# A change to a kernel

A Trainium2 kernel in Tile. Each change is traced through the code before it is run; then its result is given, and at the end why.

## The inputs

From the reference program:

~~~python
D_MODEL = 1024
BATCH = 1
SEQ = 256
DEPTH = 2
CHUNK = 64
Q_BLOCK = 128
N_MEM = 256
EPS = 1e-6
NEG_INF = -1e30
ROPE_THETA = 500000.0
RET_THETA = 10000.0
RET_HEADS = 4
RET_DK = 64
RET_DV = 128
MLA_HEADS = 8
MLA_Q_RANK = 256
MLA_KV_RANK = 128
MLA_NOPE = 64
MLA_ROPE = 32
MLA_DV = 64
DIFF_HEADS = 4
DIFF_HD = 64
DIFF_ROT = DIFF_HD // 4
N_BRANCH = 3
BRANCH_WIDTH = 512
CROSS_HEADS = 4
CROSS_HD = D_MODEL // CROSS_HEADS
D_FF = 2816
IN_SPLITS = (
    RET_HEADS * RET_DK,
    RET_HEADS * RET_DK,
    RET_HEADS * RET_DV,
    RET_HEADS * RET_DV,
    MLA_Q_RANK,
    MLA_KV_RANK + MLA_ROPE,
    2 * DIFF_HEADS * DIFF_HD,
    2 * DIFF_HEADS * DIFF_HD,
    2 * DIFF_HEADS * DIFF_HD,
    N_BRANCH * D_MODEL,
)
IN_WIDTH = sum(IN_SPLITS)
D_MIX = D_MODEL
SB_HEAD_DIM = 64
SB_HEADS = (D_MIX // 2) // SB_HEAD_DIM
SB_WIDTH = SB_HEADS * SB_HEAD_DIM
SB_BLOCK = 128
GLA_HEADS = 4
GLA_DV = (D_MIX // 2) // GLA_HEADS
GLA_DK = GLA_DV // 2
GLA_RANK = 16
N_GROUPS = 4
def setup_inputs(seed=0):
    out = dict(first_inputs(seed))
    for name, value in second_inputs(seed + 1).items():
        if name != "x":
            out[name + "_2"] = value
    return out
def setup_inputs(seed=0):
    import zlib
    import numpy as np
    out = dict(_drawn_inputs(seed))
    spreads = {}
    factors = {'mla_q_norm': 6.889,
     'mla_kv_norm': 3.339,
     'b_ada_2': 3.95,
     'norm_mix_2': 8.0,
     'norm_ffn_2': 8.0,
     'b_gk_2': 8.0,
     'q_gain_2': 8.0,
     'k_gain_2': 8.0,
     'gla_gain_2': 8.0,
     'b_router_grp_2': 8.0,
     'b_router_exp_2': 8.0}
    for name, (base, spread) in spreads.items():
        noise = np.random.default_rng([zlib.crc32(name.encode()), seed]).standard_normal(out[name].shape)
        drawn = base * np.exp(spread * noise) if base else spread * noise
        out[name] = __import__('jax').numpy.asarray(drawn.astype(out[name].dtype))
    for name, factor in factors.items():
        out[name] = (out[name] * factor).astype(out[name].dtype)
    return out
~~~

## The kernel

This version passes the check below. Parts that the changes do not touch are left out, as marked.

~~~python
import math
from collections import deque
from contextlib import ExitStack
import numpy as np
import concourse.bacc as bacc
import concourse.bass as bass
import concourse.tile as tile
from concourse import mybir
F32 = mybir.dt.float32
F32R = mybir.dt.float32r
BF16 = mybir.dt.bfloat16
I32 = mybir.dt.int32
AF = mybir.ActivationFunctionType
ALU = mybir.AluOpType
AX = mybir.AxisListType
PSUM = bass.MemoryType.PSUM
D = 1024
T = 256
DEPTH = 2
D_FF = 2816
NFB = D_FF // 256
EPS = 1e-6
NEG = -1e30
CHUNK = 64
MAGIC = 12582912.0
RET_H, MLA_H, DIFF_H, CROSS_H = 4, 8, 4, 4
ROPE_SETS = ((64, 10000.0), (32, 500000.0), (16, 500000.0))
# ... lines 28 to 33 stand in the diff
SEGMENTS = {"win_mla": [(i * 416, 416) for i in range(4)],
            "wq_b": [(k * 768 + h * 384, 384) for h in range(2) for k in range(2)],
            "wkv_b": [(h * 512, 512) for h in range(2)],
            "wlr": [(0, 128)], "w_ada": []}
def rope_inverse():
    parts = []
    for dim, theta in ROPE_SETS:
        a = np.arange(0, dim, 2, dtype=np.float32) / np.float32(dim)
        p = np.power(float(theta), a.astype(np.float64)).astype(np.float32)
        parts.append((np.float32(1.0) / p).astype(np.float32))
    return np.concatenate(parts)
def constants():
    i = np.arange(128)
    c = {}
    c["ident"] = np.eye(128, dtype=np.float32)
    c["invf"] = np.broadcast_to(rope_inverse(), (128, NROPE)).copy()
    h = np.arange(RET_H, dtype=np.float32)
    lg = np.log(1.0 - 2.0 ** (-5.0 - h)).astype(np.float32).astype(np.float64)
    dec = np.zeros((128, RET_H, 384), np.float64)
    for (m0, n0, n1, c0) in ((0, 0, 256, 0), (128, 128, 256, 256)):
        m = (m0 + i)[:, None, None]
        n = np.arange(n0, n1)[None, None, :]
        seen = (m // CHUNK) <= (n // CHUNK)
        dec[:, :, c0:c0 + n1 - n0] = np.where(seen, np.exp(lg[None, :, None] * np.abs(n - m)), 0.0)
    c["decay"] = (dec * 64 ** -0.5).astype(np.float32).reshape(128, RET_H * 384)
    mrow = np.zeros((1, 512), np.float32)
    mrow[0, :64] = 1.0
    mrow[0, 128 + 64:128 + 128] = NEG
    mrow[0, 128 + 320:128 + 384] = NEG
    c["mrow"] = mrow
    same = (i[:, None] // CHUNK) == (i[None, :] // CHUNK)
# ... lines 65 to 83 left out
def lay_out(x, mem, positions, ffn1_norms, ffn1_w13, ffn1_w2, mix_norms, w_in, mla_q_norm,
# ... lines 85 to 116 left out
    d["w_ada"], d["b_ada"], d["n_mix2"], d["n_ffn2"] = w_ada_2, b_ada_2, norm_mix_2, norm_ffn_2
# ... lines 118 to 133 left out
class Stream:
    def __init__(self, kern, keys):
        self.kern, self.keys = kern, list(keys)
        self.raws, self.done, self.ready = [], set(), deque()
        self.items = [(i, c0, n) for i, key in enumerate(self.keys)
                      for c0, n in SEGMENTS.get(key[0], [(j * 512, 512) for j in range(4)])]
        self.emitted = self.released = 0
        self.load()
    def load(self):
        k = self.kern
        while len(self.raws) < len(self.keys) and len(self.raws) - len(self.done) < k.raws:
            name, index, _ = self.keys[len(self.raws)]
            self.raws.append(k.load(k.a[name][index]))
    def pump(self, n=SPLITS):
        while n and self.emitted < min(len(self.items), self.released + SPLITS):
            i, c0, w = self.items[self.emitted]
            if i >= len(self.raws):
                return
            last = self.emitted + 1 == len(self.items) or self.items[self.emitted + 1][0] != i
            self.ready.append((i, self.kern.split(self.raws[i], c0, w, self.keys[i][2] and self.emitted % 2)))
            self.emitted += 1
            if last:
                self.done.add(i)
                self.load()
            n -= 1
    def take(self, name, index):
        self.pump()
        i, w = self.ready.popleft()
        assert self.keys[i][:2] == (name, index), (self.keys[i], name, index)
        return w
    def release(self):
# ... lines 165 to 172 stand in the diff
        self.ctx = self.ctx0 = ExitStack()
    def pool(self, name, bufs=1, **kw):
        return self.ctx.enter_context(self.tc.tile_pool(name=name, bufs=bufs, **kw))
    def bank(self, name):
        return self.mmp.tile([128, 512], F32, tag="mm", name=name)
    def mm(self, name="mm"):
        return [self.bank("%s%d" % (name, t)) for t in range(2)]
    def tp(self, name="tp"):
        return self.tpp.tile([128, 512], F32, tag="tp", name=name)
    def load(self, ap):
        n = ap.shape[-1]
        raw = self.rawp.tile([128, 2048], F32, tag="raw", name="raw")
        self.nc.sync.dma_start(raw[:, :n], ap)
        return raw
    def split(self, raw, c0, n, pool=False):
        nc = self.nc
        hi = self.hlp.tile([128, 512], F32R, tag="hi", name="hi")[:, :n]
        lo = self.hlp.tile([128, 512], F32R, tag="lo", name="lo")[:, :n]
        nc.scalar.activation(hi, raw[:, c0:c0 + n], AF.Copy)
        eng = nc.gpsimd if pool else nc.vector
        eng.tensor_tensor(out=lo, in0=raw[:, c0:c0 + n], in1=hi.bitcast(F32), op=ALU.subtract)
        return hi, lo
    def hilo(self, hi, lo, src):
        self.nc.scalar.activation(hi, src, AF.Copy)
        self.nc.vector.tensor_sub(lo, src, hi.bitcast(F32))
    def mm3(self, out, x, w, start, stop):
        (xh, xl), (wh, wl) = x, w
        te = self.nc.tensor
        te.matmul(out, xh, wh, start=start, stop=False)
        te.matmul(out, xh, wl, start=False, stop=False)
        te.matmul(out, xl, wh, start=False, stop=stop)
    def spawn(self, gen, delay=0, queue=0):
        if not self.queues[queue]:
            self.ready[queue] = self.clock + delay
            self.queues[queue].append((gen, 0))
        else:
            self.queues[queue].append((gen, delay))
    def step(self, q):
        queue = self.queues[q]
        d = next(queue[0][0], None)
# ... lines 213 to 232 left out
                return
            for q in (1, 0):
                if self.queues[q]:
                    self.step(q)
        raise RuntimeError("tasks do not end")
    def dense(self, keys, kt, n, lhs, outs, mid=None):
        total = len(keys) * kt
        for i, key in enumerate(keys):
            for s in range(kt):
                k = i * kt + s
                w = self.st.take(*key)
                for t in range(2):
                    self.mm3(outs[t][:, :n], lhs(k, t), w, k == 0, k == total - 1)
                self.st.release()
                if mid and k in mid:
                    mid[k]()
                self.tick()
    def staggered(self, keys, lhs):
        outs = self.mm("first")
        parts = []
        te = self.nc.tensor
        def run(t):
            for k0 in (0, 4):
                if t == 0:
                    parts.extend(self.st.take(*keys[k0 // 4]) for _ in range(4))
                for k in range(k0, k0 + 4):
                    for i in range(2):
                        te.matmul(outs[t], lhs(k, t)[0], parts[k][i], start=(k == 0 and i == 0), stop=False)
                for k in range(k0, k0 + 4):
                    te.matmul(outs[t], lhs(k, t)[1], parts[k][0], start=False, stop=(k == 7))
                    if t == 1:
# ... lines 264 to 270 stand in the diff
        head = len(items) - tail
        for k, c in items[:head]:
            xs = [lhs(k, t) for t in range(2)]
            w = self.st.take(*keys[k // 2])
# ... lines 275 to 282 stand in the diff
        if closing:
            closing()
        parts = [(k, c, self.st.take(*keys[k // 2])) for k, c in items[head:]]
        for c in range(2):
            for k, cc, w in parts:
                if cc == c:
                    self.mm3(ys[0][c], xs[k, 0], w, k == 0, k == total - 1)
        def rest(n, pump=0):
            for k, c, w in parts[:n]:
                self.mm3(ys[1][c], xs[k, 1], w, k == 0, k == total - 1)
                self.st.release()
            del parts[:n]
            self.st.pump(pump)
        return ys, rest
    def rstd(self, out, ms, eps=EPS, mul=1.0):
        n = ms.shape[-1]
        tmp = self.small.tile([128, n], F32, tag="rs%d" % n, name="rs_tmp")
        if mul == 1.0:
            self.nc.vector.tensor_scalar_add(tmp, ms, eps)
        else:
            self.nc.vector.tensor_scalar(tmp, ms, mul, eps, op0=ALU.mult, op1=ALU.add)
        self.nc.gpsimd.tensor_tensor(out=out, in0=tmp, in1=self.mhalf[:, :n], op=ALU.pow)
    def gain(self, ap):
        g = self.gainp.tile([128, 1024], F32, tag="gain", name="gain")
        self.nc.sync.dma_start(g, ap.unsqueeze(0).to_broadcast([128, 1024]))
        return g
    def new_h(self):
        self.hfull = tuple(self.hp.tile([128, 2, 8, 128], F32R, tag=n, name=n) for n in ("hh", "hl"))
        return [tuple(z[:, t] for z in self.hfull) for t in range(2)]
    def to_fm_g(self, src, dst, nk):
        for k0 in range(0, nk, 4):
# ... lines 314 to 328 left out
    def rstd2(self, out, ms, eps=EPS):
        tmp = self.small.tile([128, 1], F32, tag="rs1", name="rs_tmp")
        self.nc.vector.tensor_scalar(tmp, ms[:, 0:1], ms[:, 1:2], eps, op0=ALU.add, op1=ALU.add)
        self.nc.gpsimd.tensor_tensor(out=out, in0=tmp, in1=self.mhalf[:, 0:1], op=ALU.pow)
    def A(self, name):
        return self.ap.tile([128, 2, 512], F32, tag="A", name=name)
    def A1(self, name):
        return self.A(name).rearrange("p a b -> p (a b)")
    def post_load(self, post):
        if post is None:
            return None
        if post[0] == "norm":
            return self.gain(post[1])
        return self.mod(*post[1:])
    def pre_load(self, pre):
        if pre is None:
            return None, lambda: None
        if pre[0] == "norm":
            return (self.gain(pre[1]), None), lambda: None
        g, sh, fix = self.mod_norm(*pre[1:])
        return (g, sh), fix
    def add_post(self, y, t, post, g, u, junk):
        nc, x = self.nc, self.x[t]
        if post[0] == "gate":
            for i, c in enumerate(HALF):
                nc.vector.tensor_mul(u[:, c], y[i], g[:, c])
            yield
            for i, c in enumerate(HALF):
                nc.vector.tensor_add(x[:, c], x[:, c], u[:, c])
            yield
            return
# ... lines 360 to 368 stand in the diff
        for c in HALF:
            nc.vector.scalar_tensor_tensor(x[:, c], u[:, c], rs, x[:, c], op0=ALU.mult, op1=ALU.add)
        yield
    def pre_norm(self, x, g, sh, junk, h):
        nc = self.nc
        ms = self.small.tile([128, 2], F32, tag="ms", name="ms")
        rs = self.small.tile([128, 1], F32, tag="r", name="rs")
        for i, c in enumerate(HALF):
            self.square_sum(ms[:, i:i + 1], x[:, c], D, junk[:, c])
            if sh is not None and i == 0:
                nc.vector.tensor_mul(h[:, c], x[:, c], g[:, c])
        self.rstd2(rs, ms)
        if sh is not None:
            nc.vector.tensor_mul(h[:, HALF[1]], x[:, HALF[1]], g[:, HALF[1]])
        for c in HALF:
            if sh is None:
                nc.vector.scalar_tensor_tensor(h[:, c], x[:, c], rs, g[:, c], op0=ALU.mult, op1=ALU.mult)
            else:
                nc.vector.scalar_tensor_tensor(h[:, c], h[:, c], rs, sh[:, c], op0=ALU.mult, op1=ALU.add)
    def boundary(self, ys, rest, post, gp, gn, first=None, filler=None, each=None):
        tiles = [(self.A1("u"), self.A1("h")) for t in range(2)]
        hT = self.new_h() if gn is not None and each is None else None
        posts = [self.add_post(ys[t], t, post, gp, *tiles[t]) if ys is not None else iter((0, 0)) for t in range(2)]
        def post_of(t):
            next(posts[t])
        def pre_of(t):
            if gn is not None:
                self.pre_norm(self.x[t], gn[0], gn[1], *tiles[t])
        def out_of(t):
            if gn is None:
                return None
            if each is not None:
                return each(t, tiles[t][1])
            self.to_fm(tiles[t][1], hT[t], 8)
            return hT[t]
        if filler is not None:
            post_of(0)
            post_of(1)
            filler([lambda: post_of(0), lambda: pre_of(0), lambda: post_of(1), lambda: pre_of(1),
                    lambda: out_of(0), lambda: out_of(1)])
            return hT
        rest = rest or (lambda n, pump=0: None)
        post_of(0)
        rest(1, 1)
        post_of(0)
        rest(1, 1)
        pre_of(0)
        rest(2, 2)
        rest(4)
        post_of(1)
        o0 = out_of(0)
        if first is None:
            post_of(1)
            pre_of(1)
            return [o0, out_of(1)]
        self.st.pump(2)
        post_of(1)
        outs, run = self.staggered(first, lambda k, t: (hT[t][0][:, k, :], hT[t][1][:, k, :]))
        run(0)
        pre_of(1)
# ... lines 429 to 438 stand in the diff
        if name in self.dbg:
            for t in range(2):
                self.nc.sync.dma_start(self.dbg[name][t * 128:(t + 1) * 128, :], self.x[t])
        if self.stop == name and not name.startswith("m"):
            self.close_splits()
        return self.stop == name
    def setup(self):
        nc, a = self.nc, self.a
        self.queues, self.ready, self.clock, self.flags = (deque(), deque()), [0, 0], 0.0, set()
        self.flip = 0
        self.cp = self.pool("const")
        self.xp = self.pool("xp")
        self.small = self.pool("small", bufs=4)
        self.ap = self.pool("ap", bufs=9)
        self.junkp = self.pool("junk", bufs=1)
        self.gainp = self.pool("gain", bufs=4)
        self.raws = 4
        self.rawp = self.pool("raw", bufs=self.raws)
        self.hp = self.pool("hp")
        self.mmp = self.pool("mmp", bufs=6, space=PSUM)
        self.tpp = self.pool("tpp", bufs=2, space=PSUM)
        cp = self.cp
        self.x = []
        for t in range(2):
            xt = self.xp.tile([128, D], F32, name="x%d" % t)
            nc.sync.dma_start(xt, a["x"][t * 128:(t + 1) * 128, :])
            self.x.append(xt)
        self.ident = cp.tile([128, 128], F32, name="ident")
        nc.sync.dma_start(self.ident, a["ident"])
        self.mhalf = cp.tile([128, 16], F32, name="mhalf")
        nc.gpsimd.memset(self.mhalf, -0.5)
    def open_splits(self, keys):
        self.hl_ctx = ExitStack()
        self.hlp = self.hl_ctx.enter_context(self.tc.tile_pool(name="hl", bufs=SPLITS, side="right"))
        self.st = Stream(self, keys)
    def close_splits(self):
        self.hl_ctx.close()
    def setup_rope(self):
# ... lines 477 to 481 left out
        with self.tc.tile_pool(name="ropew", bufs=1) as wp:
# ... lines 483 to 498 left out
            parts, rest = [], two_pi
            for bits in (5, 13, 21):
                p = math.floor(rest * 2 ** bits) / 2 ** bits
                parts.append(p)
                rest -= p
            parts.append(rest)
            for dst, q in ((self.sin, 0.0), (self.cos, 0.25)):
                n = wp.tile([128, 2, NROPE], F32, tag="n", name="n")
                r = wp.tile([128, 2, NROPE], F32, tag="r", name="r")
                nc.vector.tensor_scalar(n, ang, 1.0 / two_pi, q, op0=ALU.mult, op1=ALU.add)
                nc.vector.tensor_scalar_add(n, n, MAGIC)
                nc.vector.tensor_scalar_add(n, n, -MAGIC)
                nc.vector.scalar_tensor_tensor(r, n, -parts[0], ang, op0=ALU.mult, op1=ALU.add)
                for p in parts[1:]:
                    nc.vector.scalar_tensor_tensor(r, n, -p, r, op0=ALU.mult, op1=ALU.add)
                yield 1
                if q:
                    nc.vector.tensor_scalar_add(r, r, math.pi / 2)
                nc.vector.tensor_scalar_min(r, r, math.pi)
                nc.vector.tensor_scalar_max(r, r, -math.pi)
                nc.scalar.activation(dst, r, AF.Sin)
    def ffn_keys(self, l, which):
        quads = self.quads(l, which)
        ada = [(l2, slice(k * 128, (k + 1) * 128), slice(q * 2048, (q + 1) * 2048))
               for l2, q in quads for k in range(8)]
        keys = []
        for j in range(NFB):
            keys += [("w13_" + which, (l, 2 * j + i), j == 0) for i in range(2)]
            if j and ada:
                keys.append(("w_ada", ada.pop(0), False))
        for i in range(NFB):
            keys.append(("w2_" + which, (l, i), False))
            if ada and any(k // 2 == i for k in self.ADA_AT):
                keys.append(("w_ada", ada.pop(0), False))
        return keys
    ADA_AT = (0, 2, 5, 8, 11, 14)
    def quads(self, l, which):
        return [(q // 3, q % 3) for q in {"10": (0, 1), "20": (2, 3), "11": (4,), "21": (5,)}[which + str(l)]]
    def ffn(self, l, which, hT, ps, pre, first):
        nc, a, tc = self.nc, self.a, self.tc
        lhs = lambda k, t: (hT[t][0][:, k, :], hT[t][1][:, k, :])
        n13, n2 = "w13_" + which, "w2_" + which
        with tc.tile_pool(name="ffn", bufs=1) as fp:
# ... lines 542 to 549 stand in the diff
                    for t in range(2):
                        nc.tensor.transpose(tp[:, f * 256 + t * 128:f * 256 + t * 128 + 128],
                                            act[:, t, f * 128:(f + 1) * 128], self.ident)
                self.hilo(ah, al, tp.rearrange("p (a b) -> p a b", a=2))
                self.flags.add((l, which, j))
                yield 0
# ... lines 556 to 562 stand in the diff
                    nc.scalar.activation(sil[:, t, :], ps[t][:, 0:256], AF.Silu)
                    nc.vector.tensor_mul(act[:, t, :], ps[t][:, 256:512], sil[:, t, :])
                ah = fp.tile([128, 2, 256], F32R, tag="ah%d" % j, name="ah%d" % j)
                al = fp.tile([128, 2, 256], F32R, tag="al%d" % j, name="al%d" % j)
                self.spawn(act_T(j, act, ah, al), 3, 1)
                acts.append((ah, al))
            def lhs2(k, t):
# ... lines 570 to 576 stand in the diff
        o = sum(HALVES[:si])
        c = self.cos[:, :, o:o + half].unsqueeze(2).to_broadcast([128, 2, heads, half])
        s = self.sin[:, :, o:o + half].unsqueeze(2).to_broadcast([128, 2, heads, half])
        x1, x2 = x[:, :, :, 0:half], x[:, :, :, half:rot]
        t1, t2 = (tmpp.tile([128, 512], F32, tag="rt", name="rt")[:, :2 * heads * half].rearrange(
            "p (t h d) -> p t h d", t=2, h=heads) for _ in range(2))
        nc.vector.tensor_mul(t1, x2, s)
        nc.vector.tensor_mul(t2, x1, s)
        nc.vector.tensor_mul(x1, x1, c)
        nc.vector.tensor_mul(x2, x2, c)
        nc.vector.tensor_sub(x1, x1, t1)
        nc.vector.tensor_add(x2, x2, t2)
    def evacuate(self, dst, ps):
        for t in range(2):
            self.nc.scalar.activation(dst[:, t, :], ps[t], AF.Copy)
    def copy(self, dst, src):
        self.flip ^= 1
        if self.flip:
            self.nc.scalar.activation(dst, src, AF.Copy)
        else:
            self.nc.vector.tensor_copy(dst, src)
    def transposes_g(self, dst, blocks, rows=128):
        n = len(blocks)
        for b0 in range(0, n, 4):
            w = min(4, n - b0)
            tp = self.tp()
            for j in range(w):
                self.nc.tensor.transpose(tp[:rows, j * 128:(j + 1) * 128], blocks[b0 + j], self.ident)
            self.copy(dst(b0, w), tp[:rows, :w * 128].rearrange("p (a b) -> p a b", a=w))
            yield 0.5
# ... lines 607 to 654 left out
        keys = [("win", (l, i), i < 2) for i in range(2)]
# ... lines 656 to 663 left out
    def mix(self, l, hT, ps, pre):
# ... lines 665 to 667 left out
        lhs = lambda k, t: (hT[t][0][:, k, :], hT[t][1][:, k, :])
        flag = lambda name: ("mix", l, name)
        done = lambda name: self.flags.add(flag(name))
        with ExitStack() as es:
# ... lines 672 to 676 left out
            def projection(b, name):
                ps = self.mm(name)
                self.dense([("win", (l, 2 * b)), ("win", (l, 2 * b + 1))], 4, 512, lhs, ps)
# ... lines 680 to 691 left out
            self.dense([("win_mla", (l, 0)), ("win_mla", (l, 1))], 4, 416, lhs, ps)
# ... lines 693 to 701 left out
            for t in range(2):
                for j, (c0, c1) in enumerate(((0, 256), (256, 384))):
                    nc.vector.scalar_tensor_tensor(qn[:, t, c0:c1], ps[t][:, c0:c1], rs[:, t, j:j + 1], gm[:, c0:c1],
                                                   op0=ALU.mult, op1=ALU.mult)
# ... lines 706 to 713 left out
            self.spawn(latent_T(), 3, 1)
# ... lines 715 to 726 left out
            for half in range(2):
                ps = self.mm("mq%d" % half)
                for k in range(2):
                    w = self.st.take("wq_b", (l, 0))
                    for t in range(2):
                        self.mm3(ps[t][:, :384], lat(k, t), w, k == 0, k == 1)
                    self.st.release()
# ... lines 734 to 743 left out
            self.spawn(heads_T(qT, qtm, "qT"), 3, 1)
# ... lines 745 to 750 left out
            for half in range(2):
                pk = self.mm("mkv%d" % half)
                w = self.st.take("wkv_b", (l, 0))
                for t in range(2):
                    self.mm3(pk[t], lat(2, t), w, True, True)
                self.st.release()
# ... lines 757 to 763 left out
            self.spawn(heads_T(kT, ktm, "kT"), 2, 0)
# ... lines 765 to 797 left out
            self.spawn(latent_pairs())
            branch = {0: (mh, ml)}
            def diff_heads():
# ... lines 801 to 811 left out
                for h in range(5):
                    if h < 4:
                        ps = self.mm("dsc")
                        for j in range(2):
                            r = slice(64 * j, 64 * j + 64)
# ... lines 817 to 819 left out
                    if h < 4:
# ... lines 821 to 823 left out
                        for q, (c0, c1) in enumerate(spans):
                            nc.vector.tensor_scalar_mul(P[:, 0, c0:c1], P[:, 0, c0:c1], rs[:, 0, q:q + 1])
                            nc.vector.scalar_tensor_tensor(P[:, 0, c0:c1], P[:, 1, c0:c1], rs[:, 1, q:q + 1],
                                                           P[:, 0, c0:c1], op0=ALU.mult, op1=ALU.add)
# ... lines 828 to 841 left out
            self.spawn(diff_heads())
# ... lines 843 to 854 left out
            def ret_pairs():
# ... lines 856 to 862 left out
                for hp in range(2):
                    ps = self.mm("rsc")
                    for j in range(2):
                        r = slice(64 * j, 64 * j + 64)
# ... lines 867 to 887 left out
            self.spawn(ret_pairs())
            zs = [None, None]
            def z_T(c):
                for t in range(2):
                    yield from self.to_fm_g(zs[c][:, t, :], tuple(z[:, 4 * c:4 * c + 4, :] for z in zT[t]), 4)
                done("z%d" % c)
            for n, name in enumerate(("latent", "diff", "ret")):
# ... lines 895 to 907 left out
                for c in range(2):
                    pp = self.mm("proj")
                    self.dense([("w_branch", (l, n, c))], 4, 512, bl, pp)
# ... lines 911 to 919 left out
                    if n == 2:
                        self.spawn(z_T(c), 2.5, 1)
# ... lines 922 to 926 left out
        return lambda filler: self.finish([("w_out", (l, i)) for i in range(4)], lz, ("norm", a["g_mix"][l, 1], False),
                                          pre, filler=filler)
    def cross_keys(self, l):
        keys = [("cross_wkv", (l, i), False) for i in range(6)]
# ... lines 931 to 934 left out
    def cross(self, l, fin, pre, first):
        nc, a, tc = self.nc, self.a, self.tc
        flag = lambda name: ("cross", l, name)
        done = lambda name: self.flags.add(flag(name))
        with ExitStack() as es:
# ... lines 940 to 943 left out
            mT = [tuple(wp.tile([128, 8, 128], F32R, tag="m%s%d" % (s, t), name="m%s%d" % (s, t)) for s in "hl")
# ... lines 945 to 954 left out
            self.spawn(memory())
# ... lines 956 to 959 left out
            def to_T(dst, name, b, lf, fl, mid=None):
                ps = self.mm("ckq")
                self.dense([(name, (l, 2 * b)), (name, (l, 2 * b + 1))], 4, 512, lf, ps, mid)
                tm = self.A("tm")
                self.evacuate(tm, ps)
                def run():
                    for t in range(2):
                        yield from self.transposes_g(lambda i, n: dst[:, 4 * b + i:4 * b + i + n, t * 128:(t + 1) * 128],
                                                     [tm[:, t, j * 128:(j + 1) * 128] for j in range(4)])
                    done(fl)
                self.spawn(run(), 4, 1)
            def values(b):
                ps = self.mm("cv")
                self.dense([("cross_wkv", (l, 4 + 2 * b)), ("cross_wkv", (l, 5 + 2 * b))], 4, 512, lm, ps)
                self.evacuate(V[:, :, b * 512:(b + 1) * 512], ps)
            def filler(steps):
# ... lines 976 to 978 left out
            hT = fin(filler)
            lhs = lambda k, t: (hT[t][0][:, k, :], hT[t][1][:, k, :])
            values(0)
            to_T(qT, "cross_wq", 0, lhs, "q0")
# ... lines 983 to 1034 left out
            self.spawn(when("q0", heads((0, 1))))
            values(1)
            ot += [tuple(wp.tile([128, 8, 128], F32R, tag="m%s%d" % (s, t), name="o%s%d" % (s, t)) for s in "hl")
                   for t in range(2)]
            to_T(qT, "cross_wq", 1, lhs, "q1")
            self.spawn(when("q1", heads((2, 3))))
            def lo(k, t):
                self.need(flag("h%d" % (k // 2)))
                return ot[t][0][:, k, :], ot[t][1][:, k, :]
            return self.finish([("cross_wo", (l, i)) for i in range(4)], lo, ("norm", a["g_cross"][l, 1], False), pre,
                               first=first)
    def ada_setup(self):
        nc = self.nc
        self.mod_dram = self.tc.dram_tile([DEPTH, 6 * D], F32, name="mods")
        c = self.cp.tile([128, 8], F32, name="cact")
        nc.sync.dma_start(c, self.a["cfm"])
        nc.scalar.activation(c, c, AF.Silu)
        self.cact = c
        self.ones = self.cp.tile([128, 128], F32, name="ones")
        nc.gpsimd.memset(self.ones, 1.0)
    def ada_step(self, l, q, k, fp):
        nc = self.nc
        def close():
            tp = self.tp("adap")
            acc = self.ada
            for g in range(4):
                nc.tensor.matmul(tp[32 * g:32 * g + 32, :], self.ones[:, 0:32], acc[:, g * 512:(g + 1) * 512],
                                 start=True, stop=True)
            row = fp.tile([128, 512], F32, tag="row", name="row")
            nc.vector.tensor_copy(row, tp)
            for g in range(4):
                c0 = q * 2048 + g * 512
# ... lines 1067 to 1081 stand in the diff
        b = self.A1("bmod")
        nc.sync.dma_start(m, self.mod_dram[l, i * D:(i + 1) * D].unsqueeze(0).to_broadcast([128, D]))
        nc.sync.dma_start(b, self.a["b_ada"][l, i * D:(i + 1) * D].unsqueeze(0).to_broadcast([128, D]))
        nc.gpsimd.tensor_tensor(out=m, in0=m, in1=b, op=ALU.add)
        return m
    def mod_norm(self, l, i, norm):
        sh = self.mod(l, i)
        g = self.mod(l, i + 1)
        n = self.A1("nmod")
        self.nc.sync.dma_start(n, norm.unsqueeze(0).to_broadcast([128, D]))
        return g, sh, lambda: self.nc.vector.scalar_tensor_tensor(g, g, 1.0, n, op0=ALU.add, op1=ALU.mult)
    def setup_block2(self):
        nc, a, cp = self.nc, self.a, self.cb
        self.tri = cp.tile([128, 6, 128], F32, name="tri")
        nc.sync.dma_start(self.tri, a["tri"].rearrange("p (a b) -> p a b", a=6))
        self.misc = cp.tile([128, 64], F32, name="misc")
        nc.sync.dma_start(self.misc, a["misc"])
        self.down = self.misc[:, 38:46]
        self.wr = cp.tile([128, DEPTH, 288], F32, name="wr")
        self.br = cp.tile([128, DEPTH, 36], F32, name="br")
        for l in range(DEPTH):
            nc.sync.dma_start(self.wr[:, l, :], a["w_router"][l])
            nc.sync.dma_start(self.br[:, l, :], a["b_router"][l].unsqueeze(0).to_broadcast([128, 36]))
        self.identb = cp.tile([128, 128], BF16, name="identb")
        self.maskb = cp.tile([128, 384], BF16, name="maskb")
        self.beforeb = cp.tile([128, 128], BF16, name="beforeb")
        self.onesb = cp.tile([128, 128], BF16, name="onesb")
        self.negones = cp.tile([128, 128], F32, name="negones")
        self.causal = cp.tile([128, 128], I32, name="causal")
        nc.gpsimd.memset(self.maskb, 0.0)
# ... lines 1112 to 1114 left out
        def rest():
# ... lines 1116 to 1120 left out
        self.spawn(rest(), 4)
# ... lines 1122 to 1127 left out
        keys = [("win2", (l, i), i < 2) for i in range(4)] + [("wlr", (l,), False)]
        keys += [("win2", (l, i), False) for i in (6, 7, 4, 5, 8, 9, 10, 11)]
        return keys + [("w_out2", (l, i), False) for i in range(4)]
    def mix2(self, l, hT, ps, pre, each):
        nc, a, tc = self.nc, self.a, self.tc
        te, A, hfull = nc.tensor, self.A, self.hfull
        lhs = lambda k, t: (hT[t][0][:, k, :], hT[t][1][:, k, :])
        flag = lambda name: ("mix2", l, name)
        done = lambda name: self.flags.add(flag(name))
# ... lines 1137 to 1143 left out
        def projection(b, name):
            ps = self.mm(name)
            self.dense([("win2", (l, 2 * b)), ("win2", (l, 2 * b + 1))], 4, 512, lhs, ps)
# ... lines 1147 to 1158 left out
        def normed(i, ps):
# ... lines 1160 to 1175 left out
            def run():
                for t in range(2):
                    yield from self.transposes_g(lambda b, w: qk[:, 4 * i + b:4 * i + b + w, t * 128:(t + 1) * 128],
                                                 [tm[:, t, j * 128:(j + 1) * 128] for j in range(4)])
                done("qk%d" % i)
            self.spawn(run(), 5, 1)
        normed(0, ps)
        normed(1, projection(1, "sbk"))
        wlh, wll = self.st.take("wlr", (l,))
        tpl = self.tp("lrt")
        for k in range(8):
            w, (xh, xl) = slice(k * 16, k * 16 + 16), (z[:, :, k, :] for z in hfull)
# ... lines 1188 to 1190 left out
        self.st.release()
# ... lines 1192 to 1197 left out
        def gates():
# ... lines 1199 to 1221 left out
            nc.vector.scalar_tensor_tensor(ex[0], g[:, :, 0:256], 0.125, ex[0], op0=ALU.mult, op1=ALU.mult)
# ... lines 1223 to 1229 left out
        self.spawn(gates(), 1, 1)
        ps = projection(3, "sbv")
        sbv = A("sbv")
        self.evacuate(sbv, ps)
        def stick(pairs):
            ps = w = None
            for hp in list(pairs) + [None]:
# ... lines 1237 to 1249 left out
                for j in range(2):
                    r = slice(64 * j, 64 * j + 64)
# ... lines 1252 to 1260 left out
                for j in range(2):
                    nc.vector.scalar_tensor_tensor(s1[:, j, :], ps[j][:, 0:384], 0.0, s1[:, j, :],
                                                   op0=ALU.max, op1=ALU.add)
                yield 4
                for j in range(2):
                    kw = dict(start=False, stop=True, skip_group_check=True)
                    te.matmul(ps[j][:, 0:384], self.tri[:, 2, :], s1[:, j, :], **kw)
                    te.matmul(ps[j][:, 128:256], self.negones, s1[:, j, 256:384], **kw)
# ... lines 1269 to 1279 left out
        def linear():
# ... lines 1281 to 1284 left out
            place = lambda t, h: slice((2 * t + h // 2) * 128, (2 * t + h // 2 + 1) * 128)
            for t in range(2):
                for h in range(4):
                    r = slice(64 * (h % 2), 64 * (h % 2) + 64)
                    cs = slice(t * 128, (t + 1) * 128)
# ... lines 1290 to 1296 left out
            for c in range(3):
                t, r = c // 2, slice(64 * (c % 2), 64 * (c % 2) + 64)
# ... lines 1299 to 1302 left out
                for hp in range(2):
                    for j in range(2):
                        rr = slice(64 * j, 64 * j + 64)
# ... lines 1306 to 1308 left out
                        else:
                            nc.vector.scalar_tensor_tensor(S[rr, hp, c, :], S[rr, hp, c - 1, :],
                                                           dec[rr, hp * 4 + c:hp * 4 + c + 1], src,
                                                           op0=ALU.mult, op1=ALU.add)
                yield 1
            ps = self.mm("go")
            for t in range(2):
                for h in range(4):
                    cs = slice(h * 128, (h + 1) * 128)
                    j, pl = h % 2, place(t, h)
                    te.matmul(ps[j][:, pl], sc[:, j, pl], gv[:, t, cs], start=True, stop=True)
                    for c in (2 * t, 2 * t + 1):
                        if c:
                            r = slice(64 * (h % 2), 64 * (h % 2) + 64)
# ... lines 1323 to 1338 left out
        self.spawn(attention())
        ps = projection(2, "gqk")
# ... lines 1341 to 1343 left out
        ps = projection(4, "gv")
# ... lines 1345 to 1347 left out
        ps = projection(5, "gr")
# ... lines 1349 to 1361 left out
        self.spawn(gated_T(), 3, 1)
# ... lines 1363 to 1367 left out
        def closing():
            es.close()
            self.rawa = self.moe_ctx.enter_context(tc.tile_pool(name="rawa", bufs=4))
        hs = self.finish([("w_out2", (l, i)) for i in range(4)], lo, ("gate", l, 2), pre, each=each, closing=closing)
# ... lines 1372 to 1382 left out
    def moe(self, l, hs, pre):
        nc, a, tc = self.nc, self.a, self.tc
        te, ve = nc.tensor, nc.vector
        with self.moe_ctx as es:
# ... lines 1387 to 1389 left out
            post = ("gate", l, 5)
# ... lines 1391 to 1416 left out
            ve.scalar_tensor_tensor(sl, o1, -3e38, sl, op0=ALU.mult, op1=ALU.add)
# ... lines 1418 to 1444 left out
            ve.tensor_scalar(rank, sel, -4096.0, 4096.0, op0=ALU.mult, op1=ALU.add)
# ... lines 1446 to 1448 left out
            def one_round():
                pools = [self.rawa] * 4 + [self.rawp] * self.raws + [rawb] * 4
                turn = [0]
                def load(ap):
                    p = pools[turn[0] % len(pools)]
                    turn[0] += 1
                    raw = p.tile([128, 2048], F32, tag="raw", name="raw")
                    nc.sync.dma_start(raw, ap)
                    return raw
# ... lines 1458 to 1477 left out
                gate = self.post_load(post)
                ys = [self.mm("ymoe%d" % t) for t in range(2)]
                for q in range(8):
                    gu = self.tp("gu")
                    for k in range(8):
                        raw = load(a["w_gu"][l, q, k])
                        for e in range(4):
                            te.matmul(gu[32 * e:32 * e + 32, :], xg[:, k, 32 * e:32 * e + 32],
                                      raw[:, e * 512:(e + 1) * 512], start=(k == 0), stop=(k == 7))
# ... lines 1487 to 1502 left out
                    ve.scalar_tensor_tensor(sil, sil, cs[:, q:q + 1], gu[:, 256:512], op0=ALU.mult, op1=ALU.mult)
# ... lines 1504 to 1514 left out
                    for f in range(2):
                        for half in range(2):
                            raw = load(a["w_dn"][l, q, 2 * f + half])
                            for e in range(4):
                                te.matmul(dn[half][32 * e:32 * e + 32, :], aT[:, f, 32 * e:32 * e + 32],
                                          raw[:, e * 512:(e + 1) * 512], start=(f == 0), stop=(f == 1))
# ... lines 1521 to 1524 left out
                    for t in range(2):
                        for half in range(2):
                            for i, y in enumerate((yh, yl)):
                                te.matmul(ys[t][half], PT[:, t, :], y[:, half, :],
                                          start=(q == 0 and i == 0), stop=(q == 7 and i == 1))
                for t in range(2):
                    for _ in self.add_post(ys[t], t, post, gate, self.A1("u"), None):
# ... lines 1532 to 1538 left out
        if pre is None:
            return None
        self.open_splits(self.mix2_keys(1))
        gn, fix = self.pre_load(pre)
        with tc.manual_schedule(engines=ORDERED):
            fix()
            return self.boundary(None, None, None, None, gn, first=[("win2", (1, 0)), ("win2", (1, 1))])
    def body(self):
# ... lines 1547 to 1549 left out
        keys = []
# ... lines 1551 to 1554 left out
        with self.tc.manual_schedule(engines=ORDERED):
            with ExitStack() as self.ctx:
# ... lines 1557 to 1559 left out
                h, ps = self.boundary(None, None, None, None, gain, first=pair("w13_1", 0))
                self.spawn(self.setup_rope(), 50)
                for l in range(DEPTH):
# ... lines 1563 to 1569 left out
                    pre, first = (gn("g_ffn1", 1, 0), pair("w13_1", 1)) if l == 0 else (("mod", 0, 0, a["n_mix2"][0]), pair("win2", 0))
                    h, ps = self.ffn(l, "2", h, ps, pre, first)
# ... lines 1572 to 1587 left out
    def run(self):
        with self.ctx0:
            self.body()
            for t in range(2):
                self.nc.sync.dma_start(self.out[t * 128:(t + 1) * 128, :], self.x[t])
def build(nc, arrays, dbg=(), stop=None):
# ... lines 1594 to 1596 left out
    with tile.TileContext(nc) as tc:
        Kernel(nc, tc, aps, out, dbg, stop).run()
# ... lines 1599 to 1606 left out
~~~

## The check

Each version is built for the chip and then run in the instruction-level simulator with its race detector on. The run must end, and the outputs must be finite and agree with the reference within bounds. A version can fail by a data race, a semaphore race, a deadlock, NaN or inf, wrong values, a read of memory that it has not written, or a refusal by the build. The simulator fills memory that was never written with NaN and refuses most reads of bytes that still belong to an earlier tile. Tile gives a tile its slot at its first write; tiles of one tag take their slots in the order in which the code first writes them, while other ready work may be reordered; a deadlock over slots is found when the kernel is built.

## Change 1, to the kernel above

~~~diff
--- before.py
+++ after.py
@@ -28,6 +28,7 @@
 HALVES = tuple(d // 2 for d, _ in ROPE_SETS)
 NROPE = sum(HALVES)
 HALF = (slice(0, 512), slice(512, 1024))
+HALF4 = tuple(slice(i * 512, (i + 1) * 512) for i in range(4))
 CAP = 32
 SPLITS = 8
 ORDERED = {mybir.EngineType.PE, mybir.EngineType.Activation, mybir.EngineType.DVE, mybir.EngineType.Pool}
@@ -165,8 +166,10 @@
         self.released += 1
     def raw(self, name, index):
         i = next(i for i, key in enumerate(self.keys) if key[:2] == (name, index))
+        return i, self.raws[i]
+    def taken(self, i):
         self.done.add(i)
-        return self.raws[i]
+        self.load()
 class Kernel:
     def __init__(self, nc, tc, a, out, dbg=None, stop=None):
         self.nc, self.tc, self.a, self.out, self.dbg, self.stop = nc, tc, a, out, dbg or {}, stop
@@ -264,7 +267,7 @@
                         self.st.release()
                         self.st.pump(1)
         return outs, run
-    def dense_out(self, keys, lhs, tail, closing=None, mid=None):
+    def dense_out(self, keys, lhs, tail, closing=None, mid=(), ada=None):
         ys = [self.mm("y%d" % t) for t in range(2)]
         total = 2 * len(keys)
         items = [(k, c) for k in range(total) for c in range(2)]
@@ -275,8 +278,8 @@
             for t in range(2):
                 self.mm3(ys[t][c], xs[t], w, k == 0, k == total - 1)
             self.st.release()
-            if mid and c == 1 and k in mid:
-                mid[k]()
+            if k + c / 2 in mid:
+                ada()
             self.tick()
         xs = {(k, t): lhs(k, t) for k, _ in items[head:] for t in range(2)}
         self.drain()
@@ -360,9 +363,10 @@
         ms = self.small.tile([128, 2], F32, tag="ms", name="ms")
         rs = self.small.tile([128, 1], F32, tag="r", name="rs")
         f = 2.0 if post[2] else 1.0
-        nc.vector.tensor_mul(u[:, HALF[0]], y[0], g[:, HALF[0]])
         for i, c in enumerate(HALF):
             self.square_sum(ms[:, i:i + 1], y[i], D / f ** 2, junk[:, c])
+            if i == 0:
+                nc.vector.tensor_mul(u[:, c], y[i], g[:, c])
         self.rstd2(rs, ms, EPS * f ** 2)
         nc.vector.tensor_mul(u[:, HALF[1]], y[1], g[:, HALF[1]])
         yield
@@ -429,10 +433,10 @@
         out_of(1)
         run(1)
         return hT, outs
-    def finish(self, keys, lhs, post, pre, closing=None, mid=None, **kw):
+    def finish(self, keys, lhs, post, pre, closing=None, mid=(), ada=None, **kw):
         gp = self.post_load(post)
         gn, fix = self.pre_load(pre)
-        ys, rest = self.dense_out(keys, lhs, 0 if "filler" in kw else SPLITS, closing, mid)
+        ys, rest = self.dense_out(keys, lhs, 0 if "filler" in kw else SPLITS, closing, mid, ada)
         fix()
         return self.boundary(ys, rest, post, gp, gn, **kw)
     def dump(self, name):
@@ -542,8 +546,9 @@
             acts = []
             adas = [self.ada_step(l2, q, k, fp) for l2, q in self.quads(l, which) for k in range(8)]
             def ada():
-                if adas:
-                    adas.pop(0)()
+                if adas and next(adas[0], 1):
+                    adas.pop(0)
+                    ada()
             def act_T(j, act, ah, al):
                 tp = self.tp()
                 for f in range(2):
@@ -556,7 +561,7 @@
             for j in range(NFB):
                 if j:
                     ps = self.mm("gu")
-                    self.dense([(n13, (l, 2 * j)), (n13, (l, 2 * j + 1))], 4, 512, lhs, ps, {3: ada})
+                    self.dense([(n13, (l, 2 * j)), (n13, (l, 2 * j + 1))], 4, 512, lhs, ps, {2: ada, 3: ada, 4: ada, 5: ada})
                 both = self.A("act")
                 sil, act = both[:, :, 0:256], both[:, :, 256:512]
                 for t in range(2):
@@ -570,7 +575,7 @@
                 self.need((l, which, k // 2))
                 return tuple(z[:, k % 2, t * 128:(t + 1) * 128] for z in acts[k // 2])
             return self.finish([(n2, (l, i)) for i in range(NFB)], lhs2, ("norm", a["g_ffn" + which][l, 1], True), pre,
-                               first=first, mid={k: ada for k in self.ADA_AT})
+                               first=first, mid=[k + i for k in self.ADA_AT for i in (0, 0.5, 1, 1.5)], ada=ada)
     def rope(self, x, heads, si, rot, tmpp):
         nc = self.nc
         half = rot // 2
@@ -1067,15 +1072,20 @@
                 nc.sync.dma_start(self.mod_dram[l:l + 1, c0:c0 + 512], row[32 * g:32 * g + 1, :])
             yield 0
         def run():
-            raw = self.st.raw("w_ada", (l, slice(k * 128, (k + 1) * 128), slice(q * 2048, (q + 1) * 2048)))
+            i, raw = self.st.raw("w_ada", (l, slice(k * 128, (k + 1) * 128), slice(q * 2048, (q + 1) * 2048)))
             if k == 0:
                 self.ada = fp.tile([128, 2048], F32, tag="ada", name="ada")
-                nc.vector.tensor_scalar_mul(self.ada, raw, self.cact[:, 0:1])
-            else:
-                nc.vector.scalar_tensor_tensor(self.ada, raw, self.cact[:, k:k + 1], self.ada, op0=ALU.mult, op1=ALU.add)
+            for c in HALF4:
+                if k == 0:
+                    nc.vector.tensor_scalar_mul(self.ada[:, c], raw[:, c], self.cact[:, 0:1])
+                else:
+                    nc.vector.scalar_tensor_tensor(self.ada[:, c], raw[:, c], self.cact[:, k:k + 1], self.ada[:, c],
+                                                   op0=ALU.mult, op1=ALU.add)
+                yield
+            self.st.taken(i)
             if k == 7:
                 self.spawn(close(), 5, 1)
-        return run
+        return run()
     def mod(self, l, i):
         nc = self.nc
         m = self.gainp.tile([128, 1024], F32, tag="gain", name="mod")
~~~

### Trace

1. The hunks, in the order of the diff:
   - `HALF4`: four 512-column slices.
   - `Stream.raw` now returns `(i, raw)`. The new `taken(i)` marks the key done and calls `load()`, touching tag "raw" with 4 slots.
   - `dense_out`: `mid` becomes a collection of positions `k + c / 2`, and each match calls `ada()`.
   - `add_post`: the multiply into `u[:, HALF[0]]` moves after the first `square_sum`.
   - `finish` passes `mid` and `ada` on.
   - `ffn.ada` advances a generator. `dense` calls it at k = 2, 3, 4, 5, and `finish` gets 24 positions.
   - `ada_step.run` becomes a generator that works on quarters of `self.ada` [128, 2048] and `raw`. `taken` and the spawn of `close()` come after the loop.

2. The `add_post` move. Could `square_sum` destroy anything the later multiply needs? It is given `y[i]` and `junk[:, c]`. In `boundary` the pair is `(self.A1("u"), self.A1("h"))`, so junk is a separate tile from `u`, while `y` and `g` are inputs. The MoE call passes `None` as junk, but its post is `("gate", l, 5)`, which returns before these lines. Both halves of `u` are still written before the additions to `x`. This closes.

3. The quarter operands. `raw[:, c]`, `self.ada[:, c]` and a [128, 1] scalar `self.cact[:, k:k + 1]` are fp32 SBUF operands on VectorE, all starting at partition 0. Four slices of 512 cover 2048 columns. Each in-place accumulation names the same bytes for input and output. Legal, and complete when all four run.

4. Are the raw tiles loaded when `self.raws[i]` is indexed? Keys for "1", layer 0, run: 0, 1 (j=0); 2, 3, ada 4 (j=1); 5, 6, ada 7 (j=2).
   - At j=1, k=2, `released` is 10 at the take, so `emitted` may reach 18. Keys 0 to 3 are done, which allows raws 0 to 7. Index 4 is there.
   - At j=2, k=2, key 4 is still held. Keys 0 to 3, 5 and 6 are done, which allows raws 0 to 9. Index 7 is there, and key 8 is available to the split.
   - At the first `w2` position, live raws are 31 (ada), 33 (ada), 35 (ada) and 36. Index 33 is there.
   - Holding one ada raw a little longer leaves the stream moving. No deadlock is found here.

5. Next, the generator protocol. `next(adas[0], 1)` returns `None` at each bare `yield`, which is false, so nothing is popped. A `yield` follows every quarter, the fourth included. Calls 1 to 4 do quarters 0 to 3 of the first key and leave it suspended after quarter 3. Call 5 resumes it, runs `taken(i)`, ends, yields the default 1, pops it and recurses into quarter 0 of the second key. So each key's ending needs one call beyond its own four.

6. Are there enough calls? `NFB` is 2816 // 256 = 11, so `dense` runs for j = 1 to 10, with k from 0 to 7 and four matches each: 40 calls. In `finish`, positions begin at 0, 2, 5, 8, 11 and 14, each with offsets 0, 0.5, 1, 1.5, and none coincide: 24. There are 22 values of k and 44 items; tail 8 leaves 36 in the head, k up to 17, so 15.5 is reached. The total is 64 calls.

   For "10", `quads` gives two entries, 16 generators, hence 64 quarters. Call 64 does quarter 3 of the sixteenth key and leaves it suspended. The ending, with `if k == 7: self.spawn(close(), 5, 1)`, has no 65th call. `ffn` ends at `return self.finish(...)` and drops the generators. The same holds for "20". For "11" and "21", 8 generators need 33 calls out of 64, so those finish.

7. What depends on that missing `close()`? It is the printed writer of `self.mod_dram[l:l + 1, c0:c0 + 512]` with `c0 = q * 2048 + g * 512`. For layer 0, q=1 that is columns 2048 to 4095, modulation chunks i = 2 and 3. `mix2` asks for `("gate", l, 2)`, and `mod` then does `dma_start(m, self.mod_dram[l, i * D:(i + 1) * D]...)`. Those DRAM bytes were never written, so the simulator holds NaN there. GpSimd adds `b` to it, `add_post` multiplies `y` by that gate, and the result is added into `x`. If the run gets that far, the residual stream becomes NaN.

8. A second place: the end of the first quad. Call 33 ends k=7 of q=0, spawns `close()` with delay 5 and, in the same call, recurses into q=1, k=0, which runs `self.ada = fp.tile(...)`. The body of `close` has not begun, since a generator body runs only at its first `next`; its `acc = self.ada` then binds the new tile. Previously the next ada step came a whole block later. So the row stored for q=0 sums q=1's partial products. Depending on how far the quarters are by then (the stepping lines are left out), it is finite but wrong. The same occurs in "20".

9. Ranking. Step 8 gives wrong shift and scale rows, visible as a value error only at the end comparison. Step 7 is certain on every schedule, because it is a count of calls in Python, and it brings NaN into the read of the gate during the run. It begins as a read of unwritten DRAM, where the simulator holds NaN. The forecast is that NaN appears on the way, with the unwritten read as the nearest alternative label.

Verdict before the run: it produces NaN or inf (chance of passing: 2 in 100).

### Result

The version produced NaN or inf.

~~~text
NonfiniteError: mods_95 has 131072 nan elements, 100%
~~~

## Trying a fix

Steps 5 to 7 found it: the missing 65th call leaves part of `mod_dram`, named "mods", unwritten. The message's 131072 elements are 128 × 1024, one broadcast chunk. The repair ends each key on its fourth call; step 8 also needs `close()` begun before the next `self.ada`.

~~~diff
--- before.py
+++ after.py
@@ -549,5 +549,4 @@
                 if adas and next(adas[0], 1):
                     adas.pop(0)
-                    ada()
             def act_T(j, act, ah, al):
                 tp = self.tp()
@@ -1077,4 +1076,6 @@
                 self.ada = fp.tile([128, 2048], F32, tag="ada", name="ada")
             for c in HALF4:
+                if c.start:
+                    yield
                 if k == 0:
                     nc.vector.tensor_scalar_mul(self.ada[:, c], raw[:, c], self.cact[:, 0:1])
@@ -1082,8 +1083,7 @@
                     nc.vector.scalar_tensor_tensor(self.ada[:, c], raw[:, c], self.cact[:, k:k + 1], self.ada[:, c],
                                                    op0=ALU.mult, op1=ALU.add)
-                yield
             self.st.taken(i)
             if k == 7:
-                self.spawn(close(), 5, 1)
+                self.spawn(close(), 2, 1)
         return run()
     def mod(self, l, i):
~~~

Sixteen keys now take exactly 64 calls, so the last `close()` is spawned. Key 8 ends at j=8, k=5, five ticks before j=9, k=2 starts the next accumulator; the delay of 2 lets `close()` bind the old one first, likely even behind the left-out queue code. Raws are freed earlier than before. The remaining risk is that queue order, or a fault in the `add_post` move that the NaN hid. Chance of passing: 87 in 100.

The patched version passed the check.

The run confirms that four calls per key, without the recursion, leave no NaN and correct values; it was not run on a chip. The patch cures the fault and keeps the quarters. It gives up three ticks of the delay before `close()`. The need for 2 instead of 5 is unproven, and the forecast's binding order rests partly on left-out stepping lines.

## Why change 1 failed

The rule is plain Python, read from the code: statements after the last `yield` run only on a further `next`. A generator stepped a fixed number of times therefore needs one more resume whenever such statements follow its last `yield`; the patched `run` has its last `yield` before the fourth quarter, so the fourth call also runs the ending.

Before the change `run` was a plain function, so one call did the whole key and, at `k == 7`, spawned `close()`; nothing was left over for a later call.

A chip is harmed too (not run): the code shows the modulation row never stored, whatever that DRAM holds.

The trace in hindsight. The forecast was right. Steps 5 to 7 decided it: the count of calls, then the read in `mod`. The recounts of 44 items, a head of 36, k up to 17, raw index 33 live and 33 calls for "11" and "21" hold.

Step 8's second fault follows from the printed code: `acc = self.ada` binds at the first `next`, after call 33 has made the new tile. The first message does not test it, and its effect rests on left-out stepping lines, as that step said. Step 9 names too few of the rows at risk: in "20" the first quad is `(0, 2)`, columns 4096 to 6143, which includes chunk 5, the gate of `("gate", l, 5)`, and not only shift and scale rows. The patched version spawns `close()` in call 32, without starting the next key there. That it begins before call 33 rests on those unseen lines and on the pass.

To carry over. When work is turned into a generator stepped from a fixed number of call sites, count the resumes including the one that runs the code after the last `yield`, and check that a spawned body binds its buffer before the next step replaces it.
